# A change to a kernel

A Trainium2 kernel in raw Bass. Each change is traced through the code before it is run; then its result is given, and at the end why.

## The inputs

From the reference program:

~~~python
D_MODEL = 1024
BATCH = 1
SEQ = 256
DEPTH = 2
N_MIXERS = 2
N_CONV_LAYERS = (DEPTH + 1) // 2
N_ATTN_LAYERS = DEPTH // 2
N_HEADS = 16
HEAD_DIM = D_MODEL // N_HEADS
MOBA_BLOCK = 256
MOBA_TOP_K = 3
Q_CHUNK = 64
CONV_WIDTH = 31
D_FF = 4 * D_MODEL
N_MOD = 6
EPS = 1e-6
GRID_W = 64
CTX_LEN = 256
CHUNK = 128
A_WIDTH = 2 * D_MODEL
A_GROUPS = 8
A_GW = A_WIDTH // A_GROUPS
HEAD_DIM_2 = 64
N_HEADS_2 = D_MODEL // HEAD_DIM_2
N_KV_HEADS = N_HEADS_2 // 4
GQA_GROUP = N_HEADS_2 // N_KV_HEADS
B_WIDTH = N_HEADS_2 * HEAD_DIM_2
KV_WIDTH = N_KV_HEADS * HEAD_DIM_2
WINDOW = 128
ATT_BLOCK = 128
BAND = ATT_BLOCK + 2 * WINDOW
ROPE_AXIS_DIM = HEAD_DIM_2 // 2
ROPE_BASE = 10000.0
LN_EPS = 1e-5
NEG_INF = -1e30
_drawn_inputs = setup_inputs
def setup_inputs(seed=0):
    out = dict(first_inputs(seed))
    for name, value in second_inputs(seed + 1).items():
        if name != "x":
            out[name + "_2"] = value
    return out
def setup_inputs(seed=0):
    import zlib
    import numpy as np
    out = dict(_drawn_inputs(seed))
    spreads = {}
    factors = {'conv_b_in': 8.0,
     'conv_dw_b': 7.645,
     'conv_ln_b': 8.0,
     'conv_b_out': 8.0,
     'attn_q_norm_g': 8.0,
     'attn_k_norm_g': 6.382,
     'ctx_2': 8.0,
     'c_ctx_2': 4.108,
     'ada_b_2': 8.0,
     'ln_b_2': 4.027,
     'a_ln_g_2': 8.0,
     'a_ln_b_2': 8.0,
     'a_b_s_2': 8.0,
     'b_w_in_2': 2.703,
     'b_sink_2': 64.0,
     'b_w_out_2': 2.768}
    for name, (base, spread) in spreads.items():
        noise = np.random.default_rng([zlib.crc32(name.encode()), seed]).standard_normal(out[name].shape)
        drawn = base * np.exp(spread * noise) if base else spread * noise
        out[name] = __import__('jax').numpy.asarray(drawn.astype(out[name].dtype))
    for name, factor in factors.items():
        out[name] = (out[name] * factor).astype(out[name].dtype)
    return out
~~~

## The kernel

This version passes the check below. Parts that the changes do not touch are left out, as marked.

~~~python
import math
from contextlib import ExitStack
import numpy as np
import concourse.bass as bass
from concourse import mybir
P = 128
D = 1024
KT = D // P
T = 256
UC = 256
UNIT = KT * UC
RING = 4
SPLITS = 2
PAIRS = 3
HEADS = 16
DH = D // HEADS
# ... lines 17 to 24 left out
EPS = 1e-6
LN_EPS = 1e-5
# ... lines 27 to 36 left out
UNITS = []
for j in range(4):
    UNITS += [("conv_a", j), ("conv_g", j)]
CONV_OUT = len(UNITS)
UNITS += [("conv_out", j) for j in range(4)]
MLP0 = len(UNITS)
UNITS += mlp_units(0)
QKV = len(UNITS)
# ... lines 45 to 47 left out
MLP1 = len(UNITS)
# ... lines 49 to 57 left out
MIX_B = len(UNITS)
# ... lines 59 to 62 left out
NW = len(UNITS)
# ... lines 64 to 67 left out
FIRST_UNITS = 3
# ... lines 69 to 138 left out
XU_WO = XU_MLP0 + 32
XU_MLP1 = XU_WO + 8
XU_A = XU_MLP1 + 32
# ... lines 142 to 160 stand in the diff
FIRST_INDEX = {n: i for i, n in enumerate(FIRST_MEAN)}
RS_PAIR = {1: (CONV_OUT + 1) % PAIRS, 5: (MIX_B + 1) % PAIRS, 7: (NW + 1) % PAIRS}
REST_DONE = {n: sum(3 if m == 1 else 1 for m in FIRST_MEAN if m <= n) for n in FIRST_MEAN}
# ... lines 164 to 188 left out
def build(nc, stream, first_in, cols_in, cond_in, const_in, x_in, ctx_in, ws_in, bs_in, out):
    with ExitStack() as ctx:
        def sb(name, shape, dt=F32):
            return ctx.enter_context(nc.sbuf_tensor(name, shape, dt))
        def sem(name):
            return ctx.enter_context(nc.semaphore(name))
        raw = sb("raw", [P, RING, UNIT])
        w_hi = sb("w_hi", [P, SPLITS, KT, UC], F32R)
        w_lo = sb("w_lo", [P, SPLITS, KT, UC], F32R)
        X = sb("X", [P, KT, T])
        C = sb("C", [P, KT, T])
        X_both = sb("X_both", [P, 2, KT, 2 * T], F32R)
        F_both = sb("F_both", [P, 2, 2 * KT * T], F32R)
        V = sb("V", [P, 8192])
        HT = sb("HT", [P, KT * T])
# ... lines 204 to 221 left out
        rows = sb("rows", [P, 3, T])
# ... lines 223 to 228 left out
        prod = ctx.enter_context(nc.psum_tensor("prod", [P, PAIRS, 1024], F32))
        misc = ctx.enter_context(nc.psum_tensor("misc", [P, 2, 512], F32))
        XH, XL = X_both[:, 0], X_both[:, 1]
# ... lines 232 to 236 left out
        first_mu, rest = rows[:, 0, :], rows[:, 1, :]
        def rs_row(n):
            return prod[:, RS_PAIR[n], 0:T] if n in FIRST_MEAN else misc[:, 0, T:2 * T]
# ... lines 240 to 253 left out
        def cl(name, i=0, n=1):
            return col[:, COLS[name] + i:COLS[name] + i + n]
        U = V[:, 0:KT * (T + PAD)].rearrange("p (k t) -> p k t", k=KT)
        CV = V[:, 2304:2304 + 2048].rearrange("p (k t) -> p k t", k=KT)
        TS = V[:, 4352:4352 + 2048].rearrange("p (k t) -> p k t", k=KT)
# ... lines 259 to 268 left out
        ROPED = [(Q[:, 2 * j:2 * j + 2, :], Q_hi[:, 2 * j:2 * j + 2, :], Q_lo[:, 2 * j:2 * j + 2, :])
# ... lines 270 to 273 left out
        H = HT[:, :].rearrange("p (k t) -> p k t", k=KT)
# ... lines 275 to 308 left out
        slot_loaded = [sem(f"slot_loaded{r}") for r in range(RING)]
# ... lines 310 to 312 left out
        unit_done = sem("unit_done")
        half_done = sem("half_done")
# ... lines 315 to 325 left out
        centred = sem("centred")
        first_summed = sem("first_summed")
        rest_added = sem("rest_added")
        rest_summed = sem("rest_summed")
        rest_turned = sem("rest_turned")
# ... lines 331 to 336 stand in the diff
        h_scaled = sem("h_scaled")
        h_final = sem("h_final")
        acts_hi = sem("acts_hi")
        acts_lo = sem("acts_lo")
        x_updated = sem("x_updated")
        drained = {"act": sem("drained_act"), "dve": sem("drained_dve"), "x": x_updated,
# ... lines 343 to 347 left out
        diag_ready = sem("diag_ready")
        u_shifted = [sem(f"u_shifted{b}") for b in range(2)]
        conv_summed = sem("conv_summed")
# ... lines 351 to 357 stand in the diff
        f_sq = sem("f_sq")
        f_lo = sem("f_lo")
        q_sum = sem("q_sum")
# ... lines 361 to 407 left out
        roped_lo = sem("roped_lo")
        block = ctx.enter_context(nc.Block())
# ... lines 410 to 419 stand in the diff
        def value_order(c):
            return (0, 1, 2, 3) if c else (2, 3, 0, 1)
        def value_bank(c, t):
            if c % 2:
                return prod[:, 1, 512 * t:512 * (t + 1)] if t < 2 else misc[:, t - 2, :]
            return prod[:, 2 if t < 2 else 0, 512 * (t % 2):512 * (t % 2 + 1)]
        def score_pair(p):
            return prod[:, 0 if p % 2 else 2, :]
        def tiles(w, n):
            return pair(w).rearrange("p (i t) -> p i t", i=2)[:, :, 0:n]
        A_OUT_2 = UNITS.index(("a_out", 1, 0))
        @block.sync
        def _(sp):
# ... lines 433 to 436 left out
            sp.dma_start(X[:, :, :], x_in).then_inc(x_loaded, 16)
            for i in range(len(FIRST_CHUNKS)):
                for n in (2 * i, 2 * i + 1):
                    sp.dma_start(first_at[n], first_in[n]).then_inc(first_loaded[n], 16)
                if i in (1, 3, 5):
                    n = i // 2
                    sp.dma_start(raw[:, n, :], stream[n]).then_inc(slot_loaded[n], 16)
# ... lines 444 to 446 left out
            for n in range(FIRST_UNITS, NS):
                if RING <= n < RING + FIRST_UNITS:
                    sp.wait_ge(unit_done, n - RING + 1)
                elif n >= RING:
                    sp.wait_ge(unit_consumed, consumed(n - RING))
                sp.dma_start(raw[:, n % RING, :], stream[n]).then_inc(slot_loaded[n % RING], 16)
# ... lines 453 to 465 left out
                if n == WHERE[MLP1 + RING]:
                    sp.wait_ge(acts_lo, SET[5])
                    sp.dma_start(C[:, :, :], ctx_in).then_inc(ctx_loaded, 16)
# ... lines 469 to 483 left out
            for k in range(0, KT, 2):
                sp.wait_ge(h_final, k + 2)
                sp.dma_start(out[:, k:k + 2, :], H[:, k:k + 2, :]).then_inc(out_stored, 16)
            sp.wait_ge(out_stored, 16 * (KT // 2))
        @block.scalar
        def _(act):
            A = nc.scalar.activation
            def split_hi(w):
                n = WHERE[w]
# ... lines 493 to 499 stand in the diff
                    ready(k)
                    A(dst[:, k, :], src[:, k, :], ACT.Square).then_inc(sq_ready, 1)
            def rstd(n):
                _, var, rs, _ = stat_rows(n)
                if n in BY_TOKEN:
                    var = rs = token_rs[:, :]
                if n not in (2, 3, 4) and n not in FIRST_MEAN:
                    nc.scalar.preload_act_table(ACT.Sqrt)
                act.wait_ge(var_prep, VAR_DONE[n])
                A(rs, var, ACT.Sqrt).then_inc(rstd_ready, 1)
            def square_pairs(n, src, which):
                for k in which:
                    act.wait_ge(centred, 8 * LN_INDEX[n] + k + 2)
                    A(H[:, k:k + 2, :], src[:, k:k + 2, :], ACT.Square).then_inc(sq_ready, 2)
            def biased_hi(n, s, bias, src=H, c=0, first=None, which=range(KT)):
                first = 8 * n if first is None else first
                for k in which:
                    act.wait_ge(h_scaled, first + k + 1)
                    A(XH[:, k, c:c + T], src[:, k, :], ACT.Identity, bias=bias(k))\
                        .then_inc(acts_hi, 1)
            def modulated_hi(m, src, c, which):
                for k in which:
                    A(XH[:, k, c:c + T], src[:, k, :], ACT.Identity, bias=mod2[:, 0, m, k:k + 1],
                      scale=mod2[:, 1, m, k:k + 1]).then_inc(acts_hi, 1)
            def shift_copies(j):
                act.wait_ge(drained["dve"], DRAINED[2 * j + 1][1])
                if j >= 2:
                    act.wait_ge(conv_summed, j - 1)
# ... lines 528 to 532 left out
            def conv_copy(j):
                act.wait_ge(conv_summed, j + 1)
                for i in range(2):
                    A(CV[:, 2 * j + i, :], conv_bank(j)[:, i, :], ACT.Identity,
                      bias=cl("conv_dw_b", 2 * j + i)).then_inc(conv_copied, 1)
# ... lines 538 to 559 left out
            def drain(w):
# ... lines 561 to 573 left out
                if kind == "conv_g":
                    j = u[1]
                    for i in range(2):
                        if j >= 1:
                            act.wait_ge(drained["dve"], DRAINED[w - 2][1])
                        A(EV[:, j % 2, i * T:(i + 1) * T], tiles(w, T)[:, i, :], ACT.Sigmoid,
                          bias=cl("conv_b_in", 8 + 2 * j + i)).then_inc(gate_sigmoid, 1)
                elif kind == "conv_out":
# ... lines 582 to 585 left out
                    for i in range(2):
# ... lines 587 to 591 left out
                        ins = A(e[:, i * T:(i + 1) * T], tiles(w, T)[:, i, :], ACT.Identity,
                                bias=gate_b[:, k:k + 1], scale=mod1[:, 2, k:k + 1])
# ... lines 594 to 668 left out
            def attention_1(a, b):
                for p in range(a, b):
# ... lines 671 to 674 left out
                    if p < KT:
                        b = p % 3
                        for off in range(2):
                            for t, (a, c) in enumerate(((0, P), (P, 3 * P))):
                                i = 2 * off + t
                                act.wait_ge(alibi_max, 4 * p + i + 1)
                                A(S1[off][:, b, a:c], S1[off][:, b, a:c], ACT.Exp,
                                  bias=sm[:, b, i:i + 1], scale=-1.0,
# ... lines 683 to 689 left out
            def roped_tiles_hi(a, b):
                for n in range(a, b):
                    src, hi, _ = ROPED[n]
                    act.wait_ge(roped, 3 * (n + 1))
                    A(hi, src, ACT.Copy).then_inc(roped_hi, 1)
            def attention_2(a, b):
                for p in range(a, b):
                    if p == 2:
                        roped_tiles_hi(4, 5)
                    if p >= 6 and p % 2 == 0:
                        k = (p - 6) // 2
                        act.wait_ge(o_gated, k + 1)
                        A(XH[:, k, 0:T], H[:, k, :], ACT.Copy).then_inc(acts_hi, 1)
# ... lines 703 to 709 left out
                    if 2 <= p < HEADS + 2:
                        h = p - 2
                        for off in range(2):
                            act.wait_ge(pair_turned, 2 * h + off + 1)
                            A(PT2[:, off, h % 2, :], prod[:, 1, 512 * off:512 * (off + 1)], ACT.Copy)\
# ... lines 715 to 717 left out
            def boundary(n):
                if n in (MLP0, QKV, MLP1):
                    i, s, shift = {MLP0: (2, 2, 3), QKV: (3, 3, 6), MLP1: (4, 5, 9)}[n]
                    rstd(i)
# ... lines 722 to 739 stand in the diff
                    act.wait_ge(row_sums, 1)
                    act.wait_ge(f_lo, 32)
                    A(RSB, misc[:, :, :].rearrange("p a (b c) -> p (a b) c", c=P), ACT.Copy)\
                        .then_inc(row_copied, 1)
# ... lines 744 to 752 stand in the diff
            A(cond_row, cond_row, ACT.Silu).then_inc(cond_sigmoid, 1)
            act.wait_ge(cond_spread, 1)
            A(cond[:, 0, :], pair(2), ACT.Copy).then_inc(cond_ready, 1)
            act.wait_ge(params_loaded, 32)
            A(beta_x[:, :], cl("ln_b_2", 0, 8), ACT.Copy, scale=ALPHA).then_inc(beta_ready, 1)
            act.wait_ge(beta_ready, 1)
            act.wait_ge(x_loaded, 16)
            squares(0, X, H, lambda k: None)
            rstd(0)
            nc.scalar.preload_act_table(ACT.Sigmoid)
            for q in range(4):
# ... lines 764 to 769 left out
                A(XH[:, 2 * q:2 * q + 2, 0:T], H[:, 2 * q:2 * q + 2, :], ACT.Copy).then_inc(acts_hi, 2)
            split_hi(FIRST_UNITS)
            for s in range(FIRST_UNITS, NW + 2):
                if s - 1 == A_OUT_2 or s >= 2 and UNITS[s - 2][0] == "conv_g":
                    drain(s - 2)
# ... lines 775 to 790 left out
                if s - 3 in JOINED and UNITS[s - 3][0] != "w2":
                    drain(s - 3)
                if s >= 2 and s - 2 not in JOINED and s - 1 != A_OUT_2 and UNITS[s - 2][0] != "conv_g":
                    drain(s - 2)
# ... lines 795 to 798 left out
                if s == COND_2_UNIT - 3:
                    act.wait_ge(cond_loaded, 32)
                    A(cond_t, cond_2, ACT.Sigmoid).then_inc(cond_sigmoid, 1)
                if s == MIX_B + 2:
                    squares(6, C, H2, lambda k: act.wait_ge(centred, 16 + k + 1))
# ... lines 804 to 813 left out
                if 0 <= s - CTX_AT < 4:
                    act.wait_ge(mod_step, MOD_DONE[VEC[2, 0, 1]])
                    act.wait_ge(ctx_loaded, 16)
                    modulated_hi(1, C, T, (2 * (s - CTX_AT), 2 * (s - CTX_AT) + 1))
                if s == CTX_AT + 4:
                    act.wait_ge(acts_lo, SET[7])
                    A(C[:, :, :], C[:, :, :], ACT.Copy, scale=ALPHA).then_inc(x_scaled, 1)
                    act.wait_ge(unit_done, UNITS.index(("w1", 1, 3, 3)) + 1)
                if 0 <= s - (CTX_AT + 4) < 4:
# ... lines 823 to 828 stand in the diff
                if s > 1 and s - 1 in FIRST_OF_SET:
                    boundary(s - 1)
            squares(7, X, H, lambda k: act.wait_ge(x_updated, XU_B + k + 1), (6, 7))
            rstd(7)
            for k in range(KT):
                act.wait_ge(h_scaled, 72 + k + 1)
                A(H[:, k, :], H[:, k, :], ACT.Identity, bias=cl("ln_b_2", 8 + k)).then_inc(h_final, 1)
        @block.gpsimd
        def _(pool):
# ... lines 838 to 844 left out
            scale(neg_sink[:, :], cl("sink", 0, HEADS), -1.0, None, ALU.mult).then_inc(sink_negated, 1)
# ... lines 846 to 861 left out
        def _(dve):
            vec = nc.vector
            stt, ts, tt = vec.scalar_tensor_tensor, vec.tensor_scalar, vec.tensor_tensor
            count = {"x": 0, "mod": 0, "dots": 0}
            def split_lo(w):
                n = WHERE[w]
# ... lines 868 to 875 stand in the diff
                    dve.wait_ge(ahead_split, sorted(AHEAD).index(w) + 1)
                else:
                    ins.then_inc(unit_consumed, 2 if w + 1 in AHEAD else 1)
            def silu_cond(part, dst, c, t):
                dve.wait_ge(cond_sigmoid, part)
                tt(dst, t, c, ALU.mult).then_inc(cond_ready, 1)
                dve.wait_ge(cond_ready, part)
            def dots(n, pieces=(0, 1)):
                _, vi, quarter = STREAM[n]
                block_no = VECTORS[vi][0]
                dve.wait_ge(slot_loaded[n % RING], 16 * (n // RING + 1))
# ... lines 887 to 975 left out
            def centre(n, src):
                m = LN_INDEX[n]
                mu, _, _, bank = stat_rows(n)
                dve.wait_ge(stat_done, MEAN_DONE[n])
                ts(mu, bank[:, T:2 * T], 1.0 / D, None, ALU.mult).then_inc(mean_ready, 1)
                dve.wait_ge(mean_ready, m + 1)
                for k in range(KT):
                    tt(src[:, k, :], src[:, k, :], mu, ALU.subtract).then_inc(centred, 1)
            def take_first_mean(n, src, count):
                dve.wait_ge(first_summed, FIRST_INDEX[n] + 1)
                ts(first_mu, misc[:, 0, T:2 * T], 1.0 / (P * FIRST_MEAN[n]), None, ALU.mult).then_inc(mean_ready, 1)
                dve.wait_ge(mean_ready, LN_INDEX[n] + 1)
                for k in range(0, count, 2):
                    tt(src[:, k:k + 2, :], src[:, k:k + 2, :], first_mu.unsqueeze(1).broadcast_to([P, 2, T]),
                       ALU.subtract).then_inc(centred, 2)
            def add_squares(n, which):
                got = 3 * FIRST_INDEX[n]
                for i in which:
                    if i > 0:
                        dve.wait_ge(squares_added, got + i)
                    dve.wait_ge(sq_ready, 8 * n + (4, 6, 7)[i])
                    a, b = ((0, 2), (0, 2), (0, 1))[i]
                    c = (2, 4, 6)[i]
                    tt(H[:, a:b, :], H[:, a:b, :], H[:, c:c + b - a, :], ALU.add).then_inc(squares_added, 1)
            def take_rest_mean(n, src, eps):
                m = FIRST_INDEX[n]
                off = misc[:, 1, T:2 * T].unsqueeze(1).broadcast_to([P, 2, T])
                def recentre(k):
                    stt(out=src[:, k:k + 2, :], in0=off, scalar=-1.0 / D, in1=src[:, k:k + 2, :],
                        op0=ALU.mult, op1=ALU.add).then_inc(recentred, 1)
                done = VAR_DONE[n] - 6
                mean, less = token_d[:, 0, :], token_d[:, 1, :]
                dve.wait_ge(squares_turned, m + 1)
                ts(token_rs[:, :], misc[:, 0, 0:2], 1.0 / D, eps, ALU.mult, ALU.add).then_inc(var_prep, 1)
                dve.wait_ge(rest_summed, m + 1)
                recentre(0)
                dve.wait_ge(rest_turned, m + 1)
                ts(mean, prod[:, RS_PAIR[n], 0:2], 1.0 / D, None, ALU.mult).then_inc(var_prep, 1)
                dve.wait_ge(var_prep, done + 2)
                stt(out=less, in0=mean, scalar=-1.0, in1=mean, op0=ALU.mult, op1=ALU.mult).then_inc(var_prep, 1)
                dve.wait_ge(var_prep, done + 3)
                tt(less, less, token_rs[:, :], ALU.add).then_inc(var_prep, 1)
                dve.wait_ge(var_prep, done + 4)
                dve.wait_ge(stat_done, STAT_DONE[n])
                stt(out=token_rs[:, :], in0=prod[:, RS_PAIR[n], 512:514], scalar=1.0 / D, in1=less,
                    op0=ALU.mult, op1=ALU.add).then_inc(var_prep, 1)
                dve.wait_ge(var_prep, done + 5)
                vec.reciprocal(token_rs[:, :], token_rs[:, :]).then_inc(var_prep, 1)
                for k in (2, 4, 6):
                    recentre(k)
            def add_rest(n, src):
                dve.wait_ge(x_updated, {5: XU_A + 30, 7: XU_B + 8}[n])
                tt(rest, src[:, 6, :], src[:, 7, :], ALU.add).then_inc(rest_added, 1)
            def variance(n, eps):
                _, var, _, bank = stat_rows(n)
                dve.wait_ge(stat_done, STAT_DONE[n])
                if n in BY_TOKEN:
                    var, bank = token_rs[:, :], misc[:, :, 0]
                else:
                    bank = bank[:, 0:T]
                ts(var, bank, 1.0 / D, eps, ALU.mult, ALU.add).then_inc(var_prep, 1)
                dve.wait_ge(var_prep, VAR_DONE[n] - 1)
                vec.reciprocal(var, var).then_inc(var_prep, 1)
# ... lines 1039 to 1046 left out
            def scale_tile(n, k, src, dst, gain):
                if n in FIRST_MEAN:
                    dve.wait_ge(recentred, 4 * FIRST_INDEX[n] + k // 2 + 1)
                stt(out=dst[:, k, :], in0=src[:, k, :], scalar=gain(k),
                    in1=rs_row(n) if n in BY_TOKEN else stat_rows(n)[2], op0=ALU.mult, op1=ALU.mult).then_inc(h_scaled, 1)
            def scale_and_split(n, s, src, dst, gain, bias, c=0, a=0, b=KT):
                dve.wait_ge(rstd_ready, n + 1)
                if n in BY_TOKEN:
                    dve.wait_ge(rstd_spread, BY_TOKEN.index(n) + 1)
                for k in range(a, b + 1):
                    if k < b:
                        scale_tile(n, k, src, dst, gain)
                    if k >= a + 1:
                        dve.wait_ge(acts_hi, SET[s] + k)
# ... lines 1061 to 1063 left out
            def modulate_and_split(s, m, src, c, first, a):
                for k in range(a, a + 3):
                    if k < a + 2:
                        ts(H[:, k, :], src[:, k, :], mod2[:, 1, m, k:k + 1],
                           mod2[:, 0, m, k:k + 1], ALU.mult, ALU.add).then_inc(h_scaled, 1)
                    if k >= a + 1:
                        dve.wait_ge(h_scaled, first + k)
                        dve.wait_ge(acts_hi, SET[s] + k)
                        tt(XL[:, k - 1, c:c + T], H[:, k - 1, :], XH[:, k - 1, c:c + T].bitcast(F32),
                           ALU.subtract).then_inc(acts_lo, 1)
            def join(w):
                u = UNITS[w]
                j = u[-1]
                dst = EV[:, w % 2, :].rearrange("p (i t) -> p i t", i=2)
                if u[0] in ("q", "k"):
# ... lines 1079 to 1085 stand in the diff
                    return
                e = EV[:, w % 2, :]
                ei = e.rearrange("p (i t) -> p i t", i=2)
                if kind == "conv_g":
# ... lines 1090 to 1105 left out
                elif kind == "w1":
# ... lines 1107 to 1110 left out
                    tt(fl, ei, fh.bitcast(F32), ALU.subtract).then_inc(f_lo, 1)
                elif kind in ("w2", "wo", "b_out"):
# ... lines 1113 to 1115 left out
                    for i in range(2):
                        k = 2 * j + i
                        if w == NW - 1:
                            dve.wait_ge(centred, 8 * LN_INDEX[7] + 8)
# ... lines 1120 to 1123 left out
                        elif w in LAST and i == 0:
                            dve.wait_ge(half_done, LAST.index(w) + 1)
                        else:
                            dve.wait_ge(unit_done, w + 1)
# ... lines 1128 to 1155 left out
                    if u[1] == 0:
                        mix_values(0)
                    mix_gates(u[1], w)
# ... lines 1159 to 1169 stand in the diff
                                op0=ALU.mult, op1=ALU.add))
                elif kind == "b_z":
                    j = u[1]
# ... lines 1173 to 1175 left out
                    tt(SZ[:, 2 * j:2 * j + 2, :], tiles(w, T), ei, ALU.mult)\
# ... lines 1177 to 1182 left out
            def rope(bank, dst, index):
                dve.wait_ge(tables_loaded, 32)
                dve.wait_ge(turned, index + 1)
# ... lines 1186 to 1190 left out
                tt(dst, dst, c2, ALU.mult).then_inc(roped, 1)
                dve.wait_ge(roped, 3 * index + 2)
                tt(dst, dst, r, ALU.add).then_inc(roped, 1)
                dve.wait_ge(roped, 3 * index + 3)
            def roped_tiles_lo(a, b):
                for n in range(a, b):
                    src, hi, lo = ROPED[n]
                    dve.wait_ge(roped_hi, n + 1)
                    tt(lo, src, hi.bitcast(F32), ALU.subtract).then_inc(roped_lo, 1)
# ... lines 1200 to 1306 left out
            def attention_2(a, b):
                dve.wait_ge(sink_negated, 1)
                for p in range(a, b):
# ... lines 1310 to 1329 left out
                    if p >= 5 and p % 2 == 1:
                        k = (p - 5) // 2
                        dve.wait_ge(pair_out, 2 * (k + 1))
                        tt(H[:, k, :], misc[:, k % 2, 0:T], SZ[:, k, :], ALU.mult).then_inc(o_gated, 1)
                    if p >= 6 and p % 2 == 0:
                        k = (p - 6) // 2
                        dve.wait_ge(acts_hi, SET[10] + k + 1)
                        tt(XL[:, k, 0:T], H[:, k, :], XH[:, k, 0:T].bitcast(F32), ALU.subtract)\
                            .then_inc(acts_lo, 1)
            def boundary(n):
                if n in (MLP0, QKV, MLP1):
                    i, s, scale, shift = {MLP0: (2, 2, 4, 3), QKV: (3, 3, 7, 6),
                                          MLP1: (4, 5, 10, 9)}[n]
                    variance(i, EPS)
# ... lines 1344 to 1372 stand in the diff
            tt(gqk[:, :], cl("qn_g"), cl("kn_g"), ALU.mult).then_inc(gqk_ready, 1)
            dve.wait_ge(gqk_ready, 1)
            dve.wait_ge(cond_ready, 1)
            for q in range(4):
                for part in (1, 0):
                    first_dots(part, q)
                    if (part, q) == (1, 0):
                        variance(0, EPS)
# ... lines 1381 to 1387 left out
            first_lo(2)
            first_lo(3)
# ... lines 1390 to 1398 stand in the diff
                    attention_2(0, 2)
                if s < NW:
                    while at < WHERE[s]:
                        dots(at)
# ... lines 1403 to 1409 stand in the diff
                    join(s - 2)
                if s - 3 in JOINED and UNITS[s - 3][0] == "w1":
                    drain(s - 3)
                if s >= 2 and not early and (s - 2 not in JOINED or UNITS[s - 2][0] != "w1"):
                    drain(s - 2)
                if s + 2 in AHEAD:
                    split_lo(s + 2)
                if s in (3, 4, 6, 8):
                    build_blocks((s - 2) // 2)
                if s in BESIDE:
                    dots(BESIDE[s], (1,))
# ... lines 1421 to 1426 stand in the diff
                if s == MIX_B + 2:
                    centre(6, C)
                if s == MIX_B + 3:
                    variance(6, LN_EPS)
                if s in (MIX_B + 4, MIX_B + 5):
                    a = 4 * (s - (MIX_B + 4))
# ... lines 1433 to 1438 stand in the diff
                if s > 1 and s - 1 in FIRST_OF_SET:
                    dve.wait_ge(mod_step, max(1, count["mod"]))
                    dve.wait_ge(unit_done, s - 1)
                    boundary(s - 1)
                    if s in BEHIND:
                        split_lo(s)
# ... lines 1445 to 1448 left out
                if 0 <= s - (CTX_AT + 4) < 4:
                    j = s - (CTX_AT + 4)
                    dve.wait_ge(x_updated, XU_A - 8 + 2 * (j + 1))
                    dve.wait_ge(unit_done, UNITS.index(("w1", 1, 3, 3)) + 1)
# ... lines 1453 to 1455 left out
            dve.wait_ge(rstd_spread, len(BY_TOKEN))
# ... lines 1457 to 1459 left out
        def _(pe):
            mm = nc.tensor.matmul
            def sum_tiles(bank, c, src, ready, which=range(KT), count=KT, done=stat_done):
                for k in which:
                    ready(k)
                    ins = mm(misc[:, bank, c:c + T], ones, src[:, k, :], start=(k == 0),
                             stop=(k == count - 1), skip_group_check=True)
                if k == count - 1:
                    ins.then_inc(done, 1)
            def token_columns(n):
                def column(out, src, b, start, stop):
                    return mm(out[:, b:b + 1], src[:, P * b:P * (b + 1)], ones[:, 0:1], start=start, stop=stop)
                m = FIRST_INDEX[n]
                pe.wait_ge(squares_added, 3 * (m + 1))
                for b in range(2):
                    for k in range(2):
                        ins = column(misc[:, 0, 0:2], H[:, k, :], b, k == 0, k == 1)
                ins.then_inc(squares_turned, 1)
                pe.wait_ge(rest_added, REST_DONE[n])
                mm(misc[:, 1, T:2 * T], ones, rest, start=True, stop=True).then_inc(rest_summed, 1)
                for b in range(2):
                    ins = column(prod[:, RS_PAIR[n], 0:2], rest, b, True, True)
                ins.then_inc(rest_turned, 1)
                pe.wait_ge(sq_ready, 8 * (n + 1))
                for b in range(2):
                    ins = column(prod[:, RS_PAIR[n], 512:514], H[:, KT - 1, :], b, True, True)
                ins.then_inc(stat_done, 1)
            def sum_squares(n, src, which=range(KT)):
                sum_tiles(1 if n == 6 else 0, 0, src,
                          lambda k: pe.wait_ge(sq_ready, 8 * n + k + 1), which)
# ... lines 1490 to 1498 stand in the diff
                              FIRST_MEAN[7], first_summed)
                else:
                    for k in which:
                        pe.wait_ge(sq_ready, 8 * n + k + 1)
                        for b in range(2):
                            ins = mm(misc[:, b, 0:1], H[:, k, P * b:P * (b + 1)], ones[:, 0:1],
                                     start=(k == 0), stop=(k == KT - 1), skip_group_check=True)
                    if k == KT - 1:
                        ins.then_inc(stat_done, 1)
            def keep_busy(w, count):
                for _ in range(count):
                    mm(tiles(w, T)[:, 0, :], ones, con[:, 0:T], start=True, stop=True)
            def spread_rstd(n):
                pe.wait_ge(rstd_ready, n + 1)
                for b in range(2):
                    ins = mm(rs_row(n)[:, P * b:P * (b + 1)], token_rs[:, b:b + 1].broadcast_to([P, P]),
                             ident, start=True, stop=True)
                ins.then_inc(rstd_spread, 1)
# ... lines 1517 to 1524 stand in the diff
                            ins = mm(conv_bank(j)[CHANS * g:CHANS * (g + 1), i, :],
# ... lines 1526 to 1534 stand in the diff
                return mm(out, lhs_lo, rhs_hi, start=False, stop=stop)
            def joined(out, lhs_hi, lhs_lo, rhs, start, stop):
                mm(out.rearrange("p (h t) -> p h t", h=2), lhs_hi, rhs, start=start, stop=stop)
                return mm(out[:, 0:T], lhs_lo, rhs[:, 0, :], start=False, stop=stop, skip_group_check=True)
            def first_part(w, q):
# ... lines 1540 to 1546 left out
                if q == 3:
                    ins.then_inc(unit_done, 1)
            def unit(w):
# ... lines 1550 to 1552 left out
                if w == FIRST_UNITS:
                    pe.wait_ge(acts_lo, KT)
                if w >= PAIRS and kind != "a_v":
                    who, n = DRAINED[w - PAIRS]
# ... lines 1557 to 1562 stand in the diff
                    pe.wait_ge(acts_lo, SET[10])
                keep_busy(w, KEEP_BUSY.get(w, 0))
                if w in SPREAD_IN:
                    n, count = SPREAD_IN[w]
# ... lines 1567 to 1571 left out
                if kind == "a_v":
# ... lines 1573 to 1578 left out
                    for t, k in order:
                        if h == 0 and k == 0:
                            if c >= 2:
                                pe.wait_ge(drained["value"], 4 * (c - 2) + value_order(c - 2).index(t) + 1)
# ... lines 1583 to 1605 left out
                else:
                    if kind == "w2":
                        pe.wait_ge(f_lo, 16 * u[1] + 4 * (u[2] + 1))
                        hi, lo, nt = F_hi[:, u[2] % 2], F_lo[:, u[2] % 2], T
                        both = F_both[:, :, KT * T * (u[2] % 2):KT * T * (u[2] % 2 + 1)]\
                            .rearrange("p h (k t) -> p h k t", k=KT)
                    elif kind == "a_out":
                        pe.wait_ge(g_lo, 4 * (u[1] + 1) - (u[2] == 0))
                        hi, lo, nt = G_hi, G_lo, 2 * T
                    else:
                        nt = 2 * T if kind in ("a_u", "a_z", "b_k") else T
                        hi, lo, both = XH, XL, X_both
# ... lines 1618 to 1785 left out
            def boundary(n):
                if n in (MLP0, QKV, MLP1):
                    for j in (2, 3):
                        early_sums({MLP0: 2, QKV: 3, MLP1: 4}[n], j)
                elif n == CONV_OUT:
# ... lines 1791 to 1799 stand in the diff
                    pe.wait_ge(params_loaded, 112)
                    pe.wait_ge(late_loaded, 32)
                    for g in range(2):
# ... lines 1803 to 1811 stand in the diff
            pe.wait_ge(cond_sigmoid, 1)
            for b in range(2):
                ins = mm(prod[:, 2, 512 * b:512 * (b + 1)], ones[0:1, :], cond_row[:, 512 * b:512 * (b + 1)],
# ... lines 1815 to 1824 left out
            for w, q in ((1, 0), (0, 1), (1, 1), (2, 0), (2, 1), (0, 2), (1, 2), (2, 2), (0, 3), (1, 3), (2, 3)):
                first_part(w, q)
            for w in range(FIRST_UNITS, NW):
# ... lines 1828 to 1833 stand in the diff
                if w == NW - 2:
                    for j in range(3):
                        early_sums(7, j)
# ... lines 1837 to 1849 left out
def _units(f):
# ... lines 1851 to 1853 left out
    rows = np.concatenate([np.arange(DH * h, DH * (h + 1)) for h in order])
# ... lines 1855 to 1857 left out
    A = 2 * D
# ... lines 1859 to 1900 left out
def _params(f):
    parts = {
# ... lines 1903 to 1979 left out
~~~

## The check

Each version is built for the chip and then run in the instruction-level simulator with its race detector on. The run must end, and the outputs must be finite and agree with the reference within bounds. A version can fail by a data race, a semaphore race, a deadlock, NaN or inf, wrong values, a read of memory that it has not written, or a refusal by the build. The simulator fills memory that was never written with NaN and refuses most reads of bytes that still belong to an earlier tile. The race detector takes semaphore waits and drains, with what follows from them, as order. Queue order serves between TensorE's matmuls and transposes, except in the row-tile case below; on another engine it does not order a compute instruction's write after an earlier compute instruction's read, whatever the distance. It also counts as data races, when nothing orders them, two engines on one PSUM bank and 32-partition quadrant, reads included; two matmuls from different row tiles of one tiling mode into one bank and quadrant; and two Pool instructions in which different Q7 cores both read or both write the same 16 partitions, the cores being counted from each operand's start partition. A wait on an engine's compute instruction covers its earlier compute instructions. Most reads of SBUF or PSUM bytes last written under another tensor's name are refused, padding included.

## Change 1, to the kernel above

~~~diff
--- before.py
+++ after.py
@@ -142,19 +142,19 @@
 XU_B = XU_A + 32
 SET = [KT * i for i in range(12)]
 FIRST_OF_SET = {CONV_OUT: 1, MLP0: 2, QKV: 3, WO: 4, MLP1: 5, MIX_A: 7, MIX_B: 8, B_OUT: 10}
-AHEAD = {MLP0 + 1: 1, QKV + 1: 0, MLP1 + 1: 1}
+AHEAD = {MLP0 + 1: 1, QKV + 1: 0, MLP1 + 1: 1, MIX_B + 1: 2}
 BEHIND = (WO + 1, B_OUT + 1)
-LAST = [MLP0 - 1, QKV - 1, MLP1 - 1, NW - 1]
-KEEP_BUSY = {CONV_OUT: 16, MLP0: 2, QKV: 2, MLP1: 2, MIX_B: 8}
-FIRST_MEAN = {7: 6}
-BY_TOKEN = (0, 2, 3, 4, 7)
-SPREAD_IN = {MLP0: (2, 3), QKV: (3, 3), MLP1: (4, 3)}
+LAST = [MLP0 - 1, QKV - 1, MLP1 - 1, MIX_B - 1, NW - 1]
+KEEP_BUSY = {CONV_OUT: 2, MLP0: 2, QKV: 2, MLP1: 2, MIX_B: 2}
+FIRST_MEAN = {1: 4, 5: 6, 7: 6}
+BY_TOKEN = (0, 1, 2, 3, 4, 5, 7)
+SPREAD_IN = {CONV_OUT: (1, 6), MLP0: (2, 3), QKV: (3, 3), MLP1: (4, 3), MIX_B: (5, 3)}
 LAST_UPDATE = {}
 for _first, _norm in ((CONV_OUT, 2), (QKV - 4, 3), (WO, 4), (MIX_B - 4, 5), (B_OUT, 7)):
     for j in range(4):
         LAST_UPDATE[_first + j] = (_norm, j)
 LN_INDEX = {1: 0, 5: 1, 6: 2, 7: 3}
-STAT_ORDER = [("var", 0), ("mean", 1), ("var", 1), ("var", 2), ("var", 3), ("var", 4), ("mean", 5), ("mean", 6), ("var", 5), ("var", 6), ("var", 7)]
+STAT_ORDER = [("var", 0), ("var", 1), ("var", 2), ("var", 3), ("var", 4), ("var", 5), ("mean", 6), ("var", 6), ("var", 7)]
 MEAN_DONE = {n: STAT_ORDER.index(("mean", n)) + 1 for n in LN_INDEX if n not in FIRST_MEAN}
 STAT_DONE = [STAT_ORDER.index(("var", n)) + 1 for n in range(8)]
 VAR_DONE = [sum(6 if n in FIRST_MEAN else 2 for n in range(m + 1)) for m in range(8)]
@@ -331,6 +331,8 @@
         squares_added = sem("squares_added")
         squares_turned = sem("squares_turned")
         recentred = sem("recentred")
+        rs_copied = sem("rs_copied")
+        conv_half = sem("conv_half")
         var_prep = sem("var_prep")
         rstd_ready = sem("rstd_ready")
         rstd_spread = sem("rstd_spread")
@@ -351,7 +353,6 @@
         conv_copied = sem("conv_copied")
         padded = sem("padded")
         gate_sigmoid = sem("gate_sigmoid")
-        silu_sigmoid = sem("silu_sigmoid")
         silu_done = sem("silu_done")
         y_ready = sem("y_ready")
         f_hi = sem("f_hi")
@@ -410,10 +411,14 @@
         def pair(w):
             return prod[:, w % PAIRS, :]
         def conv_bank(j):
-            bank = prod[:, 2, 0:2 * T] if j == 2 else misc[:, min(j, 1), :]
+            if j == 3:
+                return tiles(CONV_OUT - 1, T)
+            bank = prod[:, 2, 0:2 * T] if j == 2 else misc[:, j, :]
             return bank.rearrange("p (i t) -> p i t", i=2)
         def halves(w):
             if w in AHEAD:
+                if AHEAD[w] == 2:
+                    return XH[:, :, T:2 * T], XL[:, :, T:2 * T]
                 c = UNIT * AHEAD[w]
                 return [m[:, c:c + UNIT].rearrange("p (k c) -> p k c", k=KT) for m in (FH, FL)]
             return w_hi[:, w % SPLITS], w_lo[:, w % SPLITS]
@@ -493,7 +498,7 @@
                 act.wait_ge(slot_loaded[n % RING], 16 * (n // RING + 1))
                 if w >= FIRST_UNITS + SPLITS:
                     act.wait_ge(unit_done, w - 4 if w in AHEAD else w - SPLITS + 1)
-                A(halves(w)[0].rearrange("p k c -> p (k c)"), raw[:, n % RING, :],
+                A(halves(w)[0], raw[:, n % RING, :].rearrange("p (k c) -> p k c", k=KT),
                   ACT.Copy).then_inc(weight_hi, 1)
             def squares(n, src, dst, ready, tiles_=range(KT)):
                 for k in tiles_:
@@ -722,18 +727,18 @@
                     act.wait_ge(unit_done, n)
                     biased_hi(i, s, lambda k: mod1[:, shift, k:k + 1])
                 elif n == CONV_OUT:
-                    conv_copy(2)
-                    conv_copy(3)
-                    squares(1, CV, H, lambda k: act.wait_ge(centred, k + 1))
+                    nc.scalar.preload_act_table(ACT.Sqrt)
+                    square_pairs(1, CV, (0, 2, 4))
+                    squares(1, CV, H, lambda k: act.wait_ge(centred, k + 1), (6, 7))
                     rstd(1)
-                    for k in range(KT + 2):
+                    for k in range(KT + 1):
                         if k < KT:
                             act.wait_ge(h_scaled, 8 + k + 1)
-                            A(TS[:, k, :], H[:, k, :], ACT.Sigmoid, bias=cl("conv_ln_b", k))\
-                                .then_inc(silu_sigmoid, 1)
-                        if k >= 2:
-                            act.wait_ge(silu_done, k - 1)
-                            A(XH[:, k - 2, 0:T], TS[:, k - 2, :], ACT.Copy).then_inc(acts_hi, 1)
+                            A(TS[:, k, :], H[:, k, :], ACT.Silu, bias=cl("conv_ln_b", k))\
+                                .then_inc(silu_done, 1)
+                        if k >= 1:
+                            act.wait_ge(silu_done, k)
+                            A(XH[:, k - 1, 0:T], TS[:, k - 1, :], ACT.Copy).then_inc(acts_hi, 1)
                 elif n == WO:
                     attention_1(2, KT + 5)
                 elif n == MIX_A:
@@ -744,9 +749,10 @@
                     act.wait_ge(acts_lo, SET[8])
                     A(X[:, :, :], X[:, :, :], ACT.Copy, scale=ALPHA).then_inc(x_scaled, 1)
                 elif n == MIX_B:
-                    squares(5, X, H, lambda k: act.wait_ge(centred, 8 + k + 1))
+                    squares(5, X, H, lambda k: act.wait_ge(x_updated, XU_A + 28 + k - 5), (6, 7))
                     rstd(5)
                     biased_hi(5, 8, lambda k: shift3[:, 0, k:k + 1], H, 0, 56)
+                    A(rows[:, 2, :], rs_row(5), ACT.Copy).then_inc(rs_copied, 1)
                 elif n == B_OUT:
                     attention_2(2, HEADS + 5)
             act.wait_ge(cond_loaded, 16)
@@ -823,6 +829,8 @@
                     j = s - (CTX_AT + 4)
                     act.wait_ge(x_updated, XU_A - 8 + 2 * (j + 1))
                     modulated_hi(0, X, 0, (2 * j, 2 * j + 1))
+                if s == MIX_B:
+                    square_pairs(5, X, (0, 2, 4))
                 if s == NW:
                     nc.scalar.preload_act_table(ACT.Sqrt)
                     square_pairs(7, X, (0, 2, 4))
@@ -868,8 +876,8 @@
                 hi, lo = halves(w)
                 split = w if w in AHEAD else w + 2 if w + 1 in AHEAD else w + 1
                 dve.wait_ge(weight_hi, split - FIRST_UNITS)
-                ins = tt(lo.rearrange("p k c -> p (k c)"), raw[:, n % RING, :],
-                         hi.rearrange("p k c -> p (k c)").bitcast(F32), ALU.subtract)
+                ins = tt(lo, raw[:, n % RING, :].rearrange("p (k c) -> p k c", k=KT),
+                         hi.bitcast(F32), ALU.subtract)
                 if w in AHEAD:
                     assert WHERE[w] == WHERE[w - 1] + 1
                     ins.then_inc(ahead_split, 1)
@@ -1079,7 +1087,7 @@
                     dst = (Q if u[0] == "q" else K1)[:, 2 * j:2 * j + 2, :]
                 dve.wait_ge(block_copied, DRAINED[w][1])
                 tt(dst, tiles(w, T), dst, ALU.add).then_inc(drained["sum"], 1)
-            def drain(w):
+            def drain(w, parts=(0, 1)):
                 u = UNITS[w]
                 kind = u[0]
                 if kind == "conv_a":
@@ -1159,11 +1167,21 @@
                 elif kind == "a_out":
                     half, j = u[1], u[2]
                     dve.wait_ge(mod_step, MOD_DONE[VEC[2, 0, 2]])
-                    dve.wait_ge(unit_done, w + 1)
+                    if w not in LAST:
+                        dve.wait_ge(unit_done, w + 1)
                     dve.wait_ge(x_scaled, 2)
                     for m, buf in enumerate((X, C)):
+                        if m not in parts:
+                            continue
                         for i in range(2):
                             k = 2 * j + i
+                            if w in LAST and m == 0:
+                                dve.wait_ge(centred, 8 * LN_INDEX[5] + 8)
+                                if i == 0:
+                                    dve.wait_ge(half_done, LAST.index(w) + 1)
+                                else:
+                                    add_squares(5, (2,))
+                                    dve.wait_ge(unit_done, w + 1)
                             update_x(lambda: stt(
                                 out=buf[:, k, :], in0=tiles(w, 2 * T)[:, i, m * T:(m + 1) * T],
                                 scalar=mod2[:, 2, m, k:k + 1], in1=buf[:, k, :],
@@ -1344,29 +1362,45 @@
                     scale_and_split(i, s, X, H, lambda k: mod1[:, scale, k:k + 1],
                                     lambda k: mod1[:, shift, k:k + 1])
                 elif n == CONV_OUT:
-                    centre(1, CV)
-                    variance(1, EPS)
-                    dve.wait_ge(rstd_ready, 2)
-                    for k in range(KT + 3):
+                    def take_conv(k):
+                        stt(out=CV[:, k, :], in0=conv_bank(k // 2)[:, k % 2, :], scalar=cl("conv_dw_b", k),
+                            in1=first_mu, op0=ALU.add, op1=ALU.subtract).then_inc(centred, 1)
+                        dve.wait_ge(centred, k + 1)
+                    dve.wait_ge(conv_copied, 4)
+                    take_first_mean(1, CV, 4)
+                    dve.wait_ge(conv_summed, 3)
+                    take_conv(4)
+                    take_conv(5)
+                    tt(rest, CV[:, 4, :], CV[:, 5, :], ALU.add).then_inc(rest_added, 1)
+                    split_lo(CONV_OUT + 1)
+                    add_squares(1, (0, 1))
+                    dve.wait_ge(conv_half, 1)
+                    take_conv(6)
+                    dve.wait_ge(rest_added, 1)
+                    tt(rest, rest, CV[:, 6, :], ALU.add).then_inc(rest_added, 1)
+                    add_squares(1, (2,))
+                    dve.wait_ge(conv_summed, 4)
+                    take_conv(7)
+                    dve.wait_ge(rest_added, 2)
+                    tt(rest, rest, CV[:, 7, :], ALU.add).then_inc(rest_added, 1)
+                    take_rest_mean(1, CV, EPS)
+                    dve.wait_ge(rstd_spread, BY_TOKEN.index(1) + 1)
+                    for k in range(KT + 2):
                         if k < KT:
                             scale_tile(1, k, CV, H, lambda k: cl("conv_ln_g", k))
-                        if 1 <= k < KT + 1:
-                            i = k - 1
-                            dve.wait_ge(silu_sigmoid, i + 1)
-                            stt(out=TS[:, i, :], in0=H[:, i, :], scalar=cl("conv_ln_b", i),
-                                in1=TS[:, i, :], op0=ALU.add, op1=ALU.mult).then_inc(silu_done, 1)
-                        if k >= 3:
-                            i = k - 3
+                        if k >= 2:
+                            i = k - 2
                             dve.wait_ge(acts_hi, SET[1] + i + 1)
                             tt(XL[:, i, 0:T], TS[:, i, :], XH[:, i, 0:T].bitcast(F32),
                                ALU.subtract).then_inc(acts_lo, 1)
                 elif n == WO:
                     attention_1(2, KT + 6)
                 elif n == MIX_B:
-                    centre(5, X)
-                    variance(5, LN_EPS)
+                    add_rest(5, X)
+                    take_rest_mean(5, X, LN_EPS)
                     scale_and_split(5, 8, X, H, lambda k: gain3[:, 0, k:k + 1],
                                     lambda k: shift3[:, 0, k:k + 1])
+                    drain(MIX_B - 1, (1,))
                 elif n == B_OUT:
                     attention_2(2, HEADS + 5)
             dve.wait_ge(params_loaded, 32)
@@ -1390,9 +1424,11 @@
             split_lo(FIRST_UNITS)
             at = FIRST_UNITS
             for s in range(FIRST_UNITS, NW + 2):
-                early = s - 1 == A_OUT_2 or s > 1 and (s - 1 in FIRST_OF_SET or UNITS[s - 2][0] == "conv_g")
+                early = s - 1 == A_OUT_2 or s == MIX_B or s > 1 and (s - 1 in FIRST_OF_SET or UNITS[s - 2][0] == "conv_g")
                 if early:
-                    drain(s - 2)
+                    drain(s - 2, (0,) if s - 1 == MIX_B else (0, 1))
+                if s == MIX_B:
+                    take_first_mean(5, X, KT)
                 if s == WO + 1:
                     attention_1(0, 2)
                 if s == B_OUT + 1:
@@ -1403,7 +1439,7 @@
                         at += 1
                     if s in BESIDE:
                         dots(BESIDE[s], (0,))
-                    if s > FIRST_UNITS and s not in AHEAD and s not in BEHIND:
+                    if s > FIRST_UNITS and s not in AHEAD and s not in BEHIND and s != CONV_OUT + 1:
                         split_lo(s)
                     at += 2 if s in BESIDE else 1
                 if s - 2 in JOINED:
@@ -1421,6 +1457,8 @@
                 if s == COND_2_UNIT - 1:
                     dve.wait_ge(mod_step, MOD_DONE[BLOCK_2 - 1])
                     silu_cond(2, cond[:, :, :], cond_2, cond_t)
+                if s == MIX_B:
+                    add_squares(5, (0, 1))
                 if s == NW:
                     take_first_mean(7, X, KT)
                     add_squares(7, (0, 1))
@@ -1433,6 +1471,7 @@
                     scale_and_split(6, 9, C, H2, lambda k: gain3[:, 1, k:k + 1],
                                     lambda k: shift3[:, 1, k:k + 1], T, a, a + 4)
                 if s in (MIX_B + 6, MIX_B + 7):
+                    dve.wait_ge(rs_copied, 1)
                     for k in range(4 * (s - (MIX_B + 6)), 4 * (s - (MIX_B + 5))):
                         stt(out=X[:, k, :], in0=X[:, k, :], scalar=cl("ln_g_2", k),
                             in1=stat_rows(5)[2], op0=ALU.mult, op1=ALU.mult).then_inc(x_restored, 1)
@@ -1490,9 +1529,8 @@
             def early_sums(n, j):
                 which = (2 * j, 2 * j + 1)
                 if n == 5:
-                    for m, src in enumerate((X, C)):
-                        sum_tiles(m, T, src,
-                                  lambda k: pe.wait_ge(x_updated, XU_A + 16 + 4 * (j + 1)), which)
+                    sum_tiles(0, T, X, lambda k: pe.wait_ge(x_updated, XU_A + 16 + 4 * j + 2), which,
+                              FIRST_MEAN[5], first_summed)
                 elif n == 7:
                     pe.wait_ge(o_gated, KT)
                     sum_tiles(0, T, X, lambda k: pe.wait_ge(x_updated, XU_B + k + 1), which,
@@ -1517,8 +1555,6 @@
             def conv(j):
                 pe.wait_ge(diag_ready, j + 1)
                 pe.wait_ge(u_shifted[j % 2], 16 * SHIFTS * SHIFTS * (j // 2 + 1))
-                if j == 3:
-                    pe.wait_ge(conv_copied, 4)
                 for i in range(2):
                     for q in range(STEPS):
                         for g in range(SHIFTS):
@@ -1526,9 +1562,12 @@
                                      DG[j][:, SHIFTS * (STEPS * i + q) + g, :],
                                      U4[j % 2][:, i, g, SHIFTS * q:SHIFTS * q + T],
                                      start=(q == 0), stop=(q == STEPS - 1), skip_group_check=True)
+                    if j == 3 and i == 0:
+                        ins.then_inc(conv_half, 1)
                 ins.then_inc(conv_summed, 1)
             def conv_sums(j):
-                sum_tiles(0, T, CV, lambda k: pe.wait_ge(conv_copied, 2 * (j + 1)), (2 * j, 2 * j + 1))
+                sum_tiles(0, T, CV, lambda k: pe.wait_ge(conv_copied, 2 * (j + 1)), (2 * j, 2 * j + 1),
+                          FIRST_MEAN[1], first_summed)
             def three(out, lhs_hi, lhs_lo, rhs_hi, rhs_lo, start, stop):
                 mm(out, lhs_hi, rhs_hi, start=start, stop=False)
                 mm(out, lhs_hi, rhs_lo, start=False, stop=False)
@@ -1557,6 +1596,8 @@
                     if UNITS[w - PAIRS] == ("a_v", 5):
                         n = 14
                     pe.wait_ge(drained[who], n)
+                if w == MIX_B + 1:
+                    pe.wait_ge(rs_copied, 1)
                 wh, wl = halves(w)
                 s = FIRST_OF_SET.get(w)
                 if kind == "b_k":
@@ -1791,9 +1832,7 @@
                     conv(2)
                     conv_sums(1)
                     conv(3)
-                    conv_sums(2)
-                    conv_sums(3)
-                    sum_squares(1, H)
+                    token_columns(1)
                 elif n == WO:
                     attention_1(2, KT + 4)
                 elif n == MIX_A:
@@ -1803,9 +1842,7 @@
                         ins = mm(misc[:, g, :], ones, WS[:, 4 * g:4 * (g + 1), :], start=True, stop=True)
                     ins.then_inc(row_sums, 1)
                 elif n == MIX_B:
-                    for j in (2, 3):
-                        early_sums(5, j)
-                    sum_squares(5, H)
+                    token_columns(5)
                 elif n == B_OUT:
                     attention_2(2, HEADS + 3)
             pe.wait_ge(params_loaded, 32)
@@ -1828,6 +1865,11 @@
                 if w in FIRST_OF_SET:
                     boundary(w)
                 unit(w)
+                if w == MIX_B - 2:
+                    for j in range(3):
+                        early_sums(5, j)
+                if w == MIX_B:
+                    sum_tiles(1, T, C, lambda k: pe.wait_ge(x_updated, XU_A + 32))
                 if w == MIX_B + 1:
                     sum_squares(6, H2)
                 after(w)
~~~

### Trace

1. The hunks, in order.
   - Tables: `AHEAD` gains MIX_B+1 (slot 2), `LAST` gains MIX_B-1, `FIRST_MEAN`, `BY_TOKEN` and `SPREAD_IN` gain norms 1 and 5, `STAT_ORDER` loses two means.
   - Semaphores `rs_copied` and `conv_half` are new, `silu_sigmoid` goes.
   - `conv_bank(3)` moves to pair 1; `halves` gains `XH/XL[:, :, T:2T]`; both splits use 3-D views.
   - ACT: CONV_OUT loses two copies, takes paired squares and Silu; MIX_B takes early squares and copies the rstd row.
   - DVE: `drain` gains `parts`; a_out gets a half-wait path; CONV_OUT uses `take_conv`; MIX_B uses `add_rest`/`take_rest_mean`; the loop gains an early drain, first mean and squares.
   - PE: `early_sums(5)`, `conv`, `conv_sums`, the `rs_copied` wait, `token_columns` at both boundaries, and C's sum after unit MIX_B.

2. Counters. `FIRST_INDEX` is {1:0, 5:1, 7:2}. `STAT_ORDER` gives var0..var5 = 1..6, mean6 = 7, var6 = 8, var7 = 9. Increments: `token_columns(1)` makes 2, `token_columns(5)` 6, the C sum 7, `sum_squares(6)` 8. `VAR_DONE` is 2, 8, 10, 12, 14, 20, 22, 28; for norm 1 `done` = 2, and six increments reach 8. `REST_DONE` is 3, 4, 5: norm 1 makes three `rest_added`, the others one each. `rstd_spread` runs 0,1,2,3,4,5,7, and the last wait is 7. The counts agree.

3. conv(3) target. CONV_OUT = 8, so `tiles(7, T)` is pair 1, with i=0 at 0:256 and i=1 at 512:768, two banks. Does DVE read tile 6 while PE writes tile 7 in its bank? `conv_half` fires after i=0, and i=1 is the other bank. ACT's and DVE's earlier reads of unit 7's pair precede `U`, hence `u_shifted`, which conv(3) awaits. The removed `conv_copied` 4 wait protected misc bank 1, no longer conv(3)'s target; `conv_sums(1)` waits for 4 anyway.

4. Means of norm 1. `conv_sums(1)` ends at k=3 = 4-1 and increments `first_summed` to 1. DVE subtracts tiles 0..3 (`centred` 4), then `take_conv(4)` gives 5 and so on to 8. ACT pairs wait 2, 4, 6, then 7, 8. `add_squares` waits `sq_ready` 12, 14, 15. PE sums H0, H1 after `squares_added` 3 and H7 after `sq_ready` 16: all eight squares counted once. `rest` accumulates tiles 4..7, the ones outside the first mean. The in-place updates of `rest` wait 1 and 2. The algebra is variance about the first mean minus the squared offset, computed on every tile.

5. Can `recentre` overwrite CV under an earlier read? CV[0:2] was squared before `squares_added`; CV6 and CV7 were read for `rest` before `rest_summed`; tile 7's square precedes `stat_done`. DVE reads of H2..H6 in `add_squares` precede `scale_tile` through `squares_added`, `squares_turned`. Ordered by waits, not by queue.

6. PSUM at CONV_OUT. `RS_PAIR[1]` = 9 % 3 = 0, unit 6's pair, read before `u_shifted` for j=3. misc bank 0 is written by the columns only after DVE took the first mean; misc bank 1 only after `conv_copied` 4. `prod[0, 0:2]` and `prod[0, 512:514]` are separate banks, so DVE reading the mean does not meet the H7 columns. Warm-up matmuls of unit 8 use pair 2, whose conv(2) data DVE took before `squares_added` 3. Unit 9 overwrites pair 0 after unit 8, which needed all of `acts_lo`.

7. Silu. ACT writes TS, increments `silu_done`, waits k, and copies to XH. DVE waits `acts_hi` 8+i+1 before reading TS and XH. `ACT.Silu` is already used for `cond_row`. H writes by the early squares now precede conv(3)'s end; whether the diagonals live in HT is in lines left out.

8. `split_lo(CONV_OUT + 1)` moves inside the boundary. Its wait is `weight_hi` 7; ACT's hi split of 9 needs unit 7 and its slot loaded. No cycle. If 9 were in `BESIDE`, consumption order would change; that table is left out.

9. Slot 2 of `AHEAD`. ACT's split of MIX_B+1 waits `unit_done` MIX_B-3, so all units through the second half's first a_out are done, and a_out reads G, not X_both. The next writes of XH cols T:2T are norm 6's, around s = MIX_B+4, behind later unit waits. DVE's lo split follows `weight_hi`. The split order matches the existing formula: `w` counts w-3, `w-1` counts w-2. Stream adjacency, asserted in `split_lo`, rests on a hidden table.

10. MIX_B first mean. Unit MIX_B-2 is a_out(1,2). PE then waits x_updated XU_A+26, supplied by `drain(MIX_B-2)` at s=MIX_B, now early. That drain needs only unit MIX_B-2. `first_summed` becomes 2 at k=5, and DVE subtracts from X 0..7, `centred` 16. Is X6 shifted before its update? The update adds to buf, so the shift persists. ACT squares pairs on 10, 12, 14.

11. Last drain. DVE waits `centred` 16 and `half_done` 4, updates X6 (XU_A+29); ACT squares it and `sq_ready` is 47; `add_squares(5, (2,))` passes; then X7 (XU_A+30). `add_rest` waits 30. C's part comes after the scaling, giving XU_A+32, which PE wants only after unit MIX_B. No cycle. The `half_done` increment in the unit is left out, as is whether PE's loop over the units still calls `early_sums(5, ...)` through `LAST_UPDATE`; the existing norm 7 needs both handled.

12. The rstd row. `rs_row(5)` is pair (MIX_B+1) % 3. ACT's copy into rows 2 follows `biased_hi`, which needs `h_scaled` 64, hence every DVE read of that bank; no read against read. DVE's next drain reads pair (MIX_B-1) % 3. Unit MIX_B+1 waits `rs_copied` before overwriting, and DVE waits it before restoring X. misc bank 1 takes C's sum after unit MIX_B consumed `acts_lo`, past all `recentre` reads.

13. Weighing. No printed line yields a race, a cycle or a wrong count. The riskiest access is ACT's read of `rs_row(5)` beside DVE's reads and PE's reuse; `h_scaled` 64 and `pe.wait_ge(rs_copied, 1)` close it. Remaining doubt sits in left-out aliases and in the left-out lines of PE's loop. The forecast is that the version passes.

Verdict before the run: it passes the check (chance of passing: 75 in 100).

### Result

The version passed the check.

## Why change 1 passed

A near version failed with a data race:

~~~text
PsumBankConflict: PSUM bank conflict (core 0): PE WRITE(prod) and the earlier DVE READ(prod) both use PSUM bank 0, partitions 0-31, and nothing orders them: the earlier instruction is DVE instruction #147 and engine PE is only synchronized with DVE instructions through #142.
[cut]
~~~

From that version to this one:

~~~diff
--- before.py
+++ after.py
@@ -1385,5 +1385,5 @@
                     tt(rest, rest, CV[:, 7, :], ALU.add).then_inc(rest_added, 1)
                     take_rest_mean(1, CV, EPS)
-                    dve.wait_ge(rstd_spread, 1)
+                    dve.wait_ge(rstd_spread, BY_TOKEN.index(1) + 1)
                     for k in range(KT + 2):
                         if k < KT:
~~~

`RS_PAIR[1]` is (8 + 1) % 3 = 0, so `rs_row(1)` is `prod[:, 0, 0:T]`, in PSUM bank 0. At CONV_OUT, `spread_rstd(1)` makes PE write that row, and `scale_tile(1, ...)` makes DVE read it.

The change removes `dve.wait_ge(rstd_ready, 2)`. The only printed wait on another engine between DVE's last statistics work and its first read of the row is therefore the one on `rstd_spread`; the wait on `recentred` in `scale_tile` is on DVE's own work. Norm 0's spread already brings that semaphore to 1. With `BY_TOKEN` now (0, 1, 2, 3, 4, 5, 7), `BY_TOKEN.index(1) + 1` is 2, a value reached only by norm 1's spread. That spread itself waits for `rstd_ready` 2.

The near version waits for 1, which is already met, so `scale_tile` can read bank 0 before or during the spread. The message reports this: a PE WRITE of `prod` in bank 0 against DVE READ #147, with PE synchronized only through #142. Likely #147 is one of the first `scale_tile` reads and the write is the spread; the message does not name them.

The deciding rule comes from the check and the message: two engines on one bank and quadrant need an order. The Trainium skill's PSUM page says such a collision raises an error and gives colliding readers mostly wrong data. The near version on a chip is not run. Early reads would also scale by whatever the row held.

The trace in hindsight. No step reached the line that decides. Step 2 counts `rstd_spread` as "0,1,2,3,4,5,7", which puts norm 1 second, but never ties the value 2 to DVE's wait. Step 6 checks bank 0 for the columns and the mean, yet omits the spread's write against the `scale_tile` reads. Step 13 named another access as riskiest.

Step 10 is false in "needs only unit MIX_B-2": that drain also waits on `mod_step` and on `x_scaled` 2.

Steps 7, 8, 9 and 11 rested in part on left-out lines: the aliases of HT, `BESIDE`, the stream adjacency, the `half_done` increment and PE's loop over the units. The pass settles these for the simulator's check only.

To carry over. When a norm joins a list whose position sets a shared semaphore's value, and the change drops another wait, check that the remaining wait needs that norm's own increment before its PSUM row is read.
